# A change to a kernel

A Trainium2 kernel in raw Bass. Each change is traced through the code before it is run; then its result is given, and at the end why.

## The inputs

From the reference program:

~~~python
D_MODEL = 1024
BATCH = 1
SEQ = 512
DEPTH = 1
N_META = 16
ATTN_HEADS = 8
ATTN_HEAD_DIM = 64
ATTN_WIDTH = ATTN_HEADS * ATTN_HEAD_DIM
IDX_HEADS = 8
IDX_HEAD_DIM = 64
IDX_SCALE = (IDX_HEADS ** -0.5) * (IDX_HEAD_DIM ** -0.5)
ATTN_SCALE = ATTN_HEAD_DIM ** -0.5
TOPK_MAX = 256
Q_BLOCK = 128
HGRN_HEADS = 4
HGRN_KEY_DIM = 128
HGRN_VAL_DIM = 128
HGRN_WIDTH = HGRN_HEADS * HGRN_VAL_DIM
CHUNK = 64
MIX_WIDTH = ATTN_WIDTH + HGRN_WIDTH
IN_WIDTH = 4 * ATTN_WIDTH + IDX_HEADS * IDX_HEAD_DIM + IDX_HEAD_DIM + IDX_HEADS + 4 * HGRN_WIDTH
ROPE_THETA = 500000.0
ROPE_FRACTION = 4
EPS = 1e-6
kernel_name = "hymba_dsa_hgrn2_hybrid"
_drawn_inputs = setup_inputs
def setup_inputs(seed: int = 0) -> dict:
    key = jax.random.key(seed)
    ks = jax.random.split(key, 12)
    f32 = jnp.float32
    return {
        "x": jax.random.normal(ks[0], (BATCH, SEQ, D_MODEL), f32),
        "meta_tokens": jax.random.normal(ks[1], (N_META, D_MODEL), f32),
        "mix_norm": 1.0 + 0.05 * jax.random.normal(ks[2], (DEPTH, D_MODEL), f32),
        "w_in": jax.random.normal(ks[3], (DEPTH, D_MODEL, IN_WIDTH), f32) * D_MODEL ** -0.5,
        "idx_k_norm_g": 1.0 + 0.05 * jax.random.normal(ks[4], (DEPTH, IDX_HEAD_DIM), f32),
        "idx_k_norm_b": 0.02 * jax.random.normal(ks[5], (DEPTH, IDX_HEAD_DIM), f32),
        "attn_out_norm": 1.0 + 0.05 * jax.random.normal(ks[6], (DEPTH, ATTN_WIDTH), f32),
        "hgrn_lb_logits": 0.5 * jax.random.normal(ks[7], (DEPTH + 1, HGRN_WIDTH), f32),
        "hgrn_out_norm": 1.0 + 0.05 * jax.random.normal(ks[8], (DEPTH, HGRN_VAL_DIM), f32),
        "w_out": jax.random.normal(ks[9], (DEPTH, MIX_WIDTH, D_MODEL), f32) * MIX_WIDTH ** -0.5,
        "final_norm": 1.0 + 0.05 * jax.random.normal(ks[10], (D_MODEL,), f32),
    }
def setup_inputs(seed=0):
    import zlib
    import numpy as np
    out = dict(_drawn_inputs(seed))
    spreads = {}
    factors = {'attn_out_norm': 3.068, 'hgrn_lb_logits': 2.737, 'hgrn_out_norm': 2.949}
    for name, (base, spread) in spreads.items():
        noise = np.random.default_rng([zlib.crc32(name.encode()), seed]).standard_normal(out[name].shape)
        drawn = base * np.exp(spread * noise) if base else spread * noise
        out[name] = __import__('jax').numpy.asarray(drawn.astype(out[name].dtype))
    for name, factor in factors.items():
        out[name] = (out[name] * factor).astype(out[name].dtype)
    return out
~~~

## The kernel

This version passes the check below. Parts that the changes do not touch are left out, as marked.

~~~python
from contextlib import ExitStack
import numpy as np
import concourse.bass as bass
from concourse import mybir
ACT = mybir.ActivationFunctionType
ALU = mybir.AluOpType
AX = mybir.AxisListType
F32 = mybir.dt.float32
F32R = mybir.dt.float32r
U8 = mybir.dt.uint8
P = 128
SEQ, D, NMETA = 512, 1024, 16
HEADS, HD = 8, 64
AW = HEADS * HD
GH, GK = 4, 128
TILES = SEQ // P
META = TILES
KC = D // P
QUARTERS = 4
KQ = KC // QUARTERS
TOPK = min(256, SEQ // 4)
RAW, RING, PROBS = 3, 6, 4
LEVELS = 7
TOP_OPS = 8
INF_LEVEL = LEVELS
EPS = 1e-6
ATTN_SCALE = HD ** -0.5
IDX_SCALE = (8 ** -0.5) * (64 ** -0.5)
NEG = -1.0e30
TAKEN = -3.0e38
IKW = 72
GROUPS = {
# ... lines 33 to 45 left out
ORDER = list(GROUPS)
def row_chunk(g, k):
    return (k + KC // 2) % KC if g in ("o0", "o1") else k
# ... lines 49 to 57 left out
    after = (u > p).astype(np.float32)
# ... lines 59 to 67 left out
PIECES = 7
BLOCKS = [(0, 64, 64, 128), (0, 32, 32, 64), (64, 96, 96, 128)]
def rope_tables():
    half = HD // 4 // 2
    inv = np.float32(500000.0) ** (-np.arange(half, dtype=np.float32) * np.float32(2.0) / np.float32(2 * half))
    pos = np.zeros((P, TILES + 1), np.float32)
    for t in range(TILES):
        pos[:, t] = NMETA + t * P + np.arange(P)
    pos[:NMETA, META] = np.arange(NMETA)
    ang = (pos[:, :, None] * inv.astype(np.float32)).astype(np.float32)
    cos, sin = np.cos(ang.astype(np.float64)), np.sin(ang.astype(np.float64))
    return (np.concatenate([cos, cos], 2).astype(np.float32), np.concatenate([-sin, sin], 2).astype(np.float32))
def schedule():
    s = []
    def proj(g, i):
        s.append(("proj", g, GROUPS[g][2][i]))
    def weights(g, *qs):
        s.extend(("weights", g, q) for q in qs)
    def group(g, between=None):
        units = GROUPS[g][2]
        nxt = ORDER[ORDER.index(g) + 1] if g != ORDER[-1] else None
        between = between or {}
        for i in range(len(units)):
            if i == max(0, len(units) - 2) and nxt:
                weights(nxt, 0, 1)
            if i == len(units) - 1 and nxt:
                weights(nxt, 2)
            proj(g, i)
            if i == len(units) - 1 and nxt:
                weights(nxt, 3)
            s.extend(between.get(i, []))
    def gates(t, hp, levels):
        return [("gate", t, hp, l) for l in levels]
    def turn(t, hp):
        last = (t, hp) == (TILES - 1, 1)
        nt, nhp = (t, 1) if hp == 0 else (t + 1, 0)
        out = [("piece", t, hp, 0)]
        if hp == 1 and not last:
            out += [("kT", nt)]
        out += [("piece", t, hp, 1), ("piece", t, hp, 2)]
        if last:
            return out + [("piece", t, hp, j) for j in range(3, PIECES)] + [("out", t), ("mixH", t)]
        out += [("decay", nt, nhp, 1)] + [("suffix", t)] * (hp == 1)
        for j in range(3, PIECES):
            out += [("piece", t, hp, j)]
            if j < PIECES - 1:
                out += gates(nt, nhp, [LEVELS + 2 - j])
        out += [("decay", nt, nhp, 0)]
        if hp == 1:
            out += [("out", t)]
        out += gates(nt, nhp, [3, 2, 1, 0])
        if hp == 1:
            out += [("state", t)]
        out += gates(nt, nhp, [INF_LEVEL])
        if hp == 0 and t:
            out += [("mixH", t - 1)]
        return out
    def index(b):
        return [("index", b, h) for h in range(8)]
    def attend(first, last):
        out = []
        for n in range(first, last):
            b, h = divmod(n, HEADS)
            if b < TILES:
                out.append(("probT", b, h))
            ahead, ah = divmod(n + 3, HEADS)
            if ahead < TILES:
                if ah == 0:
                    out.append(("meta", ahead))
                out.append(("score", ahead, ah))
                if ah == HEADS - 1:
                    out.append(("pmeta", ahead))
            if n:
                pb, ph = divmod(n - 1, HEADS)
                if pb < TILES:
                    out.append(("pv", pb, ph))
                if ph == HEADS - 3:
                    out.append(("metaT", pb))
                if ph == HEADS - 1:
                    out.append(("attn", pb))
                if ph == 1 and pb:
                    out.append(("mixA", pb - 1))
                if ph == 2 and pb:
                    out.append(("mixT", pb - 1, 0))
        return out
    rounds = [(kind, r, b) for r in range(TOPK // 8) for kind in ("find", "take") for b in range(1, TILES)]
    def top(n, steps=()):
        out, steps, n = [], list(steps), min(n, len(rounds))
        for i in range(n):
            out.append(rounds.pop(0))
            out += steps[len(steps) * i // n:len(steps) * (i + 1) // n]
        return out + (steps if n == 0 else [])
    s += [("norm", 0), ("hT", 0, 0)]
    weights("hf", 0)
    s += [("hT", 0, 1), ("norm", 1)]
    weights("hf", 1, 2)
    s += [("floor",), ("hT", 1, 0), ("hT", 1, 1)]
    weights("hf", 3)
    s += [("norm", 2)]
    group("hf", {0: [("hT", 2, 0), ("hT", 2, 1), ("norm", 3)],
                 1: [("hT", 3, 0), ("hT", 3, 1), ("norm", META)],
                 2: [("hT", META, 0), ("hT", META, 1)]})
    group("ikw", {0: [("ikT",)]})
    logs = [("log", t) for t in GROUPS["hf"][2]]
    group("iq", {0: [logs[0], ("kiT",), ("ropeT", "iq", 1)],
                 1: [logs[1], ("ropeT", "iq", 2)] + index(1),
                 2: [logs[2], ("ropeT", "iq", 3)] + index(2)[0:4]})
    T = TOP_OPS
    group("hi", {0: [logs[3]] + index(2)[4:], 1: [logs[4]] + index(3)[0:4], 2: index(3)[4:], 3: top(T), 4: top(T)})
    group("hq", {0: top(T, [("suffix", META), ("kT", 0)]), 1: top(T, [("state", META)]),
                 2: top(T, [("decay", 0, 0, 1), ("decay", 0, 0, 0)]),
                 3: top(6, gates(0, 0, [6, 5, 4, 3, 2, 1, 0, INF_LEVEL]))})
    group("hg", {0: top(8, turn(0, 0)), 1: top(6, turn(0, 1)), 2: top(8, turn(1, 0)), 3: top(6, turn(1, 1))})
    group("ag", {0: top(8, turn(2, 0)), 1: top(6, turn(2, 1)), 2: top(8, turn(3, 0)), 3: top(96, turn(3, 1))})
    group("ak", {0: [("ropeT", "ak", META)], 1: [("ropeT", "ak", 0), ("biases",)], 2: [("ropeT", "ak", 1)],
                 3: [("ropeT", "ak", 2)], 4: []})
    group("aq", {0: [("ropeT", "ak", 3)], 1: [("ropeT", "aq", 0)], 2: [("ropeT", "aq", 1)], 3: [("ropeT", "aq", 2)]})
    group("av", {0: [("ropeT", "aq", 3), ("meta", 0), ("score", 0, 0), ("score", 0, 1), ("score", 0, 2)],
                 1: attend(0, 7), 2: attend(7, 13), 3: attend(13, 18) + [("mixT", 0, 1)],
                 4: [("mixT", 1, 1)] + attend(18, 22)})
    group("o0", {0: [("mixT", 2, 1)] + attend(22, 26), 1: [("mixT", 3, 1)] + attend(26, 30),
                 2: attend(30, 33) + [("mixA", 3), ("mixT", 3, 0)]})
    group("o1", {1: [("final", 0)], 2: [("final", 1)], 3: [("final", 2), ("final", 3)]})
    return s
SCHEDULE = schedule()
def fill_before(step, part):
    return {"meta": 4, "kiT": 8, "ropeT": 2, "suffix": 0, "kT": 0, "decay": 0.5, "out": 2, "gate": 0,
            "mixH": 0, "hT": 0, "log": 0, "find": 0, "take": 0}.get(step[0], 1)
def tensor_order():
    order, between = [], []
    for step in SCHEDULE:
        if step[0] == "proj":
            _, g, t = step
            needs = {}
            for i, (s, _) in enumerate(between):
                if s[0] == "hT" and (s[1] == t or g in ("hq", "ikw")) or g in ("o0", "o1") and s == ("mixT", t, 1):
                    needs[0] = i + 1
                if g in ("o0", "o1") and s == ("mixT", t, 0):
                    needs[KC // 2] = i + 1
            first = needs.get(0, 0)
            order += between[:first]
            between = between[first:]
            want = np.cumsum([fill_before(*s) for s in between])
            done = 0
            for k in range(KC):
                while k and done < needs.get(k, 0) - first:
                    order.append(between[done])
                    done += 1
                order.append((step, k))
                while done < len(between) and (k == KC - 1 or want[done] * (KC - 1) <= (k + 1) * want[-1]):
                    order.append(between[done])
                    done += 1
            between = []
        else:
            between.append((step, None))
    early = [(("proj", "o1", 0), k) for k in range(KC // 2)]
    order = [o for o in order if o not in early]
    wait = order.index((("mixT", TILES - 1, 0), None))
    return order[:wait] + early + order[wait:] + between
TENSOR_ORDER = tensor_order()
class Order:
    def __init__(self, keys):
        self.keys = list(keys)
        self.n = {k: i for i, k in enumerate(self.keys)}
        assert len(self.n) == len(self.keys), [k for k in self.keys if self.keys.count(k) > 1][:5]
    def at(self, key):
        return self.n[key] + 1
class Banks:
    def __init__(self, full, free, turns):
        self.full, self.free = full, free
        self.order = Order([k for k, _ in turns])
        self.bank = dict(turns)
        seen = {}
        self.turn = {}
        for k, b in turns:
            self.turn[k] = seen.get(b, 0)
            seen[b] = self.turn[k] + 1
    def wait_free(self, eng, key):
        if self.turn[key]:
            eng.wait_ge(self.free[self.bank[key]], self.turn[key])
    def wait_full(self, eng, key):
        eng.wait_ge(self.full, self.order.at(key))
    def wait_freed(self, eng, key):
        eng.wait_ge(self.free[self.bank[key]], self.turn[key] + 1)
    def freed(self, key):
        return self.free[self.bank[key]]
def units():
    return [s[1:] for s in SCHEDULE if s[0] == "proj"]
def hymba_layer(nc, x, meta_tokens, mix_norm, w_in, idx_g, idx_b, attn_g, lb_logits, hgrn_g, w_out,
                final_g, t_ident, t_cos, t_sin, t_sums, t_after, t_kept, t_causal, out):
    with ExitStack() as ctx:
        def sb(name, shape, dt=F32, where=ctx):
            return where.enter_context(nc.sbuf_tensor(name, shape, dt))
        def sem(name):
            return ctx.enter_context(nc.semaphore(name))
# ... lines 263 to 266 left out
        w_lo = sb("w_lo", [P, RING, KQ, 512], F32R)
        ident = sb("ident", [P, P])
        cos = sb("cos", [P, TILES + 1, 16])
        sin = sb("sin", [P, TILES + 1, 16])
        sums = sb("sums", [P, LEVELS + 1, P], F32R)
        after = sb("after", [P, P], F32R)
        kept = sb("kept", [P, PIECES - 1, P], U8)
        bias = [sb(f"bias{b}", [P, (b + 1) * P]) for b in range(TILES)]
        rows = sb("rows", [P, 2, 512])
        temp = sb("temp", [P, 2, 512])
        mixH = sb("mixH", [P, TILES, 512])
        small = sb("small", [P, 128])
        gcol = sb("gcol", [P, KC])
# ... lines 280 to 298 left out
            kiT = sb("kiT", [P, SEQ], where=r1)
# ... lines 300 to 307 left out
        with ExitStack() as r2:
            g_hi = sb("g_hi", [P, TILES + 1, 512], F32R, where=r2)
            g_lo = sb("g_lo", [P, TILES + 1, 512], F32R, where=r2)
            hk = sb("hk", [P, TILES + 1, 512], where=r2)
            hv = sb("hv", [P, TILES + 1, 512], where=r2)
            hqT = sb("hqT", [P, GH, SEQ], where=r2)
            E = sb("E", [P, LEVELS + 1, 2, P], where=r2)
            q_inf = sb("q_inf", [P, GH, P], where=r2)
            A = sb("A", [P, GH, P], where=r2)
            S = sb("S", [P, GH, GK], where=r2)
            hkT = sb("hkT", [P, GH, P], where=r2)
            k_end = sb("k_end", [P, 512], where=r2)
        with ExitStack() as r2:
            kT = sb("kT", [P, 4, SEQ], where=r2)
            kmT = sb("kmT", [P, 4, 2 * NMETA], where=r2)
            V = sb("V", [P, TILES, 512], where=r2)
# ... lines 324 to 328 left out
            probT = sb("probT", [P, 2, SEQ], where=r2)
# ... lines 330 to 333 left out
        lb, half_span, logits = mixH[:, 0, :], mixH[:, 1, :], mixH[:, 2:4, :]
        middle = lb
        staged = hqT[:, :, :].rearrange("p h t -> p (h t)")
        attn_row, attn_squares = temp[:, 0, :], temp[:, 1, :]
        bank = [ctx.enter_context(nc.psum_tensor(f"bank{i}", [P, 512], F32)) for i in range(8)]
        s_ident, s_staged, s_rot, s_causal = sem("s_ident"), sem("s_staged"), sem("s_rot"), sem("s_causal")
        s_xin = [sem(f"s_xin{t}") for t in range(TILES + 1)]
        s_gb, s_logits, s_idxg, s_gcol = sem("s_gb"), sem("s_logits"), sem("s_idxg"), sem("s_gcol")
        s_raw = [sem(f"s_raw{i}") for i in range(RAW)]
        s_whi, s_wlo_dve, s_wlo_pool, s_wused = sem("s_whi"), sem("s_wlo_dve"), sem("s_wlo_pool"), sem("s_wused")
# ... lines 344 to 346 left out
        s_mhalf, s_lb, s_lbexp = sem("s_mhalf"), sem("s_lb"), sem("s_lbexp")
        s_tanh, s_pv, s_pmsub, s_pmexp, s_iqw = sem("s_tanh"), sem("s_pv"), sem("s_pmsub"), sem("s_pmexp"), sem("s_iqw")
        s_fk, s_ghi, s_glo = sem("s_fk"), sem("s_ghi"), sem("s_glo")
# ... lines 350 to 366 left out
        full = {n: sem(f"{n}_full") for n in ("pj", "tr", "sd", "mi")}
        free = {n: {b: sem(f"{n}_free{b}") for b in bs}
                for n, bs in (("pj", (0, 1)), ("tr", (2, 3)), ("sd", (4, 5)), ("mi", (6, 7)))}
        def of(*kinds):
            return [s for s in SCHEDULE if s[0] in kinds]
        pj = Banks(full["pj"], free["pj"], [(u, i % 2) for i, u in enumerate(units())])
# ... lines 373 to 389 left out
            if s[0] in ("out", "attn"):
                mi_turns.append((s, 7))
        mi = Banks(full["mi"], free["mi"], mi_turns)
        quarters = Order([s[1:] for s in of("weights")])
        def lo_on_pool(n):
            g, q = quarters.keys[n]
            return q % 2 == 1 if g == "hf" else q % 2 == 0 if g in ("ikw", "iq") else g not in ("o0", "o1")
        lo_pool = Order([k for i, k in enumerate(quarters.keys) if lo_on_pool(i)])
        lo_dve = Order([k for i, k in enumerate(quarters.keys) if not lo_on_pool(i)])
        used = Order([k for k in quarters.keys if k[1] != QUARTERS - 1])
        def wait_lo(eng, key):
            if key in lo_pool.n:
                eng.wait_ge(s_wlo_pool, lo_pool.at(key))
            else:
                eng.wait_ge(s_wlo_dve, lo_dve.at(key))
        def wait_slot_used(eng, n):
            if n >= RING:
                g, q = quarters.keys[n - RING]
                if q == QUARTERS - 1:
                    pj.wait_full(eng, (g, GROUPS[g][2][-1]))
                else:
                    eng.wait_ge(s_wused, used.at((g, q)))
        norms = Order([s[1] for s in of("norm")])
# ... lines 413 to 421 left out
        gates = Order([s[1:] for s in of("gate")])
# ... lines 423 to 433 left out
        yunits = Order([u for u in units() if u[0] in ("o0", "o1")])
        def rows_of(t):
            return NMETA if t == META else P
        def cols_of(t):
            return slice(SEQ, SEQ + NMETA) if t == META else slice(t * P, (t + 1) * P)
        def temp_of(u):
            return temp[0:(rows_of(u[1]) if u[0] == "hf" else P), temps.n[u] % 2, :]
        def f_of(t):
            if t == META:
                return k_end[0:NMETA, :]
            return E[:, :, :, :].rearrange("p l h t -> p (l h t)")[:, t * 512:(t + 1) * 512]
        def wait_temp(eng, u):
            n = temps.n[u]
            if n < 2:
                return
            old = temps.keys[n - 2]
            if old[0] == "hf":
                eng.wait_ge(s_fk, hfs.at(old[1]))
            else:
                pj.wait_freed(eng, old)
        def heads_of(ap, n=HEADS):
            return ap.rearrange("p (h d) -> p h d", h=n)
        block = ctx.enter_context(nc.Block())
        @block.sync
        def _(sp):
            def load_x(t):
                r = rows_of(t)
                n = norms.n[t]
                if n >= 3:
                    tr.wait_full(sp, ("hT", norms.keys[n - 3], 1))
                src = meta_tokens if t == META else x[0, t * P:(t + 1) * P, :]
                sp.dma_start(x_t[0:r, n % 3, :], src).then_inc(s_xin[t], 16)
            def load_w(n):
                g, q = quarters.keys[n]
                c0, width, _ = GROUPS[g]
                w = w_out[0] if g in ("o0", "o1") else w_in[0]
                k0 = row_chunk(g, q * KQ)
                src = w[k0 * P:(k0 + KQ) * P, c0:c0 + width]
                if n >= RAW:
                    wait_lo(sp, quarters.keys[n - RAW])
                sp.dma_start(w_raw[:, n % RAW, :, 0:width], src.rearrange("(k p) c -> p k c", p=P))\
                    .then_inc(s_raw[n % RAW], 16)
            load_x(0)
            load_w(0)
            load_w(1)
            load_x(1)
            load_w(2)
            load_x(2)
            load_w(3)
            load_x(3)
            load_w(4)
            load_x(META)
            for n in range(5, len(quarters.keys)):
                load_w(n)
                if quarters.keys[n] == ("o0", 0):
                    pj.wait_freed(sp, ("av", META))
                    sp.wait_ge(s_vzero, 2)
                    for h in range(HEADS):
                        sp.dma_start(V_meta[h * NMETA:(h + 1) * NMETA, h * HD:(h + 1) * HD],
                                     v_row[:, h * HD:(h + 1) * HD]).then_inc(s_vm, 16)
                    sp.dma_start(fb[:], final_g.rearrange("(o c) -> o c", o=1).broadcast_to([P, D])).then_inc(s_fb, 16)
                if quarters.keys[n] == ("ikw", 3):
                    tr.wait_full(sp, ("hT", META, 1))
                    sp.dma_start(idx_gb[:, 0, :], idx_g[0:1, :].broadcast_to([P, 64])).then_inc(s_idxg, 16)
                    sp.dma_start(idx_gb[:, 1, :], idx_b[0:1, :].broadcast_to([P, 64])).then_inc(s_idxg, 16)
                if quarters.keys[n] == ("o0", 3):
                    sp.wait_ge(s_mixH, 4)
                    for t in range(TILES):
                        sp.dma_start(y[:, t, :], x[0, t * P:(t + 1) * P, :]).then_inc(s_xres[t], 16)
            for t in range(TILES):
                sp.wait_ge(s_fin, t + 1)
                sp.dma_start(out[0, t * P:(t + 1) * P, :], y[:, t, :]).then_inc(s_out, 16)
            sp.wait_ge(s_out, 16 * TILES)
        @block.gpsimd
        def _(pool):
            steps = [0]
            def link(ins):
                steps[0] += 1
                ins.then_inc(s_p, 1)
                pool.wait_ge(s_p, steps[0])
            def rstd(dst, src, scale, done, r=P, eps=EPS):
                link(pool.tensor_scalar(dst, src, scale, eps, ALU.mult, ALU.add))
                pool.tensor_tensor(dst, dst, mhalf[0:r, 0:dst.shape[1]], ALU.pow).then_inc(done, 1)
            link(pool.memset(mhalf, -0.5))
            pool.memset(A[:, :, :], 0.0).then_inc(s_azero, 1)
            for step in SCHEDULE:
# ... lines 520 to 526 left out
                if kind == "norm":
                    t = step[1]
                    r = rows_of(t)
                    pool.wait_ge(s_sq, norms.at(t))
                    rstd(rs_x[0:r, t:t + 1], sq_x[0:r, t:t + 1], 1.0 / D, s_rstd, r)
                elif kind == "weights" and step[1:] in lo_pool.n:
# ... lines 533 to 544 left out
                elif kind == "proj" and step[1:] == ("ak", META):
                    sd.wait_full(pool, ("decay", 3, 1, 0, 1))
                    pool.memset(kmT[:, :, :], 0.0).then_inc(s_vzero, 1)
                    tr.wait_full(pool, ("kT", 3))
                    pool.wait_ge(s_X, gates.at((3, 1, INF_LEVEL)))
                    pool.wait_ge(s_kend, suffixes.at(2))
                    mi.wait_full(pool, ("out", 3))
# ... lines 552 to 560 left out
        def _(act):
            steps = [0]
            def link(ins):
                steps[0] += 1
                ins.then_inc(s_a, 1)
                act.wait_ge(s_a, steps[0])
            act.dma_start(gb[:], mix_norm[0:1, :].broadcast_to([P, D])).then_inc(s_gb, 16)
            act.dma_start(ident[:], t_ident).then_inc(s_ident, 16)
            def load_tables():
                act.dma_start(logits, lb_logits.rearrange("(o a) c -> o a c", o=1).broadcast_to([P, 2, 512]))\
                    .then_inc(s_logits, 16)
                act.dma_start(staged[:, 0:1024], t_sums).then_inc(s_staged, 16)
                act.dma_start(staged[:, 1024:1152], t_after).then_inc(s_staged, 16)
                act.dma_start(staged[:, 1152:1152 + 6 * P], t_kept.rearrange("p j t -> p (j t)")).then_inc(s_staged, 16)
                act.dma_start(cos[:], t_cos).then_inc(s_rot, 16)
                act.dma_start(sin[:], t_sin).then_inc(s_rot, 16)
                act.dma_start(bias[0][:], t_causal).then_inc(s_causal, 16)
                act.dma_start(gcol[:, 0:4], attn_g.rearrange("o (k p) -> p (o k)", p=P),
                              allow_slow_non_contiguous=True).then_inc(s_gcol, 16)
                for k in range(4, 8):
                    act.dma_start(gcol[:, k:k + 1], hgrn_g.rearrange("o (k p) -> p (o k)", p=P),
                                  allow_slow_non_contiguous=True).then_inc(s_gcol, 16)
            def weights_hi(g, q):
                n = quarters.n[(g, q)]
                width = GROUPS[g][1]
                wait_slot_used(act, n)
                act.wait_ge(s_raw[n % RAW], 16 * (n // RAW + 1))
                if g in ("o0", "o1"):
                    act.wait_ge(s_gcol, 80)
                    for j in range(KQ):
                        k = row_chunk(g, q * KQ + j)
                        ins = act.activation(w_hi[:, n % RING, j, :], w_raw[:, n % RAW, j, :], ACT.Copy,
                                             scale=gcol[:, k:k + 1])
                else:
                    ins = act.activation(w_hi[:, n % RING, :, 0:width], w_raw[:, n % RAW, :, 0:width], ACT.Copy)
                ins.then_inc(s_whi, 1)
            def unit(g, t):
# ... lines 598 to 602 left out
                if g in ("hf", "hq", "hg", "ag"):
                    wait_temp(act, u)
                    pj.wait_full(act, u)
                    ins = act.activation(temp_of(u), src[0:r, :], ACT.Tanh, scale=0.5)
                    ins.then_inc(pj.freed(u) if g == "hf" else s_tanh, 1)
                elif g == "hi":
                    pj.wait_full(act, u)
# ... lines 610 to 615 left out
                elif g == "ikw":
                    pj.wait_full(act, u)
                    act.activation(ikT[0:IKW, :], src[0:IKW, :], ACT.Copy).then_inc(pj.freed(u), 1)
                else:
                    n = ropes.n[u]
                    if n >= 2:
                        tr.wait_full(act, ("ropeT",) + ropes.keys[n - 2])
                    pj.wait_full(act, u)
                    act.activation(rows[0:r, n % 2, :], src[0:r, :], ACT.Copy).then_inc(pj.freed(u), 1)
            for step in SCHEDULE:
                kind = step[0]
                if kind == "norm":
                    t = step[1]
                    r = rows_of(t)
                    act.wait_ge(s_xin[t], 16)
                    if norms.n[t]:
                        act.wait_ge(s_sq, norms.n[t])
                    act.activation(rows[0:r, :, :].rearrange("p a b -> p (a b)"), x_t[0:r, norms.n[t] % 3, :],
                                   ACT.Square, accum_out=sq_x[0:r, t:t + 1]).then_inc(s_sq, 1)
                    if norms.n[t] == 1:
                        load_tables()
                elif kind == "floor":
                    act.wait_ge(s_lbexp, 1)
                    act.activation(logits, logits, ACT.Exp).then_inc(s_lb, 1)
                elif kind == "hT":
                    _, t, half = step
                    r = rows_of(t)
                    b = bank[tr.bank[step]]
# ... lines 644 to 650 left out
                elif kind == "log":
                    t = step[1]
                    r = rows_of(t)
                    if hfs.n[t] == 0:
                        act.wait_ge(s_staged, 48)
                        act.activation(sums[:, :, :].rearrange("p l t -> p (l t)"), staged[:, 0:1024], ACT.Copy)
                        act.activation(after[:], staged[:, 1024:1152], ACT.Copy)
                    act.wait_ge(s_fk, hfs.at(t))
                    link(act.activation(f_of(t), f_of(t), ACT.Ln))
                    act.activation(g_hi[0:r, t, :], f_of(t), ACT.Copy).then_inc(s_ghi, 1)
                elif kind == "ikT":
                    tr.wait_full(act, step)
                    act.activation(ik_row[:, :, :], bank[tr.bank[step]][:, 0:TILES * IKW]
                                   .rearrange("p (t c) -> p t c", t=TILES), ACT.Copy).then_inc(tr.freed(step), 1)
                elif kind == "kiT":
                    tr.wait_full(act, step)
                    act.activation(kiT[:, :], bank[tr.bank[step]][:, :], ACT.Copy).then_inc(tr.freed(step), 1)
                elif kind == "ropeT":
                    _, g, t = step
# ... lines 670 to 757 left out
                elif kind == "metaT":
                    tr.wait_full(act, step)
                    if step[1]:
                        mi.wait_full(act, ("attn", step[1] - 1))
                    act.activation(pmT[:, :], bank[tr.bank[step]][:, 0:P], ACT.Copy).then_inc(tr.freed(step), 1)
                elif kind == "attn":
# ... lines 764 to 771 left out
                elif kind == "final":
                    t = step[1]
                    pj.wait_freed(act, ("o1", t))
                    if finals.n[t]:
                        act.wait_ge(s_ysq, finals.n[t])
# ... lines 777 to 779 left out
        def _(dve):
            steps = [0]
            def mark(ins):
                steps[0] += 1
                ins.then_inc(s_v, 1)
                return steps[0]
            def link(ins):
                dve.wait_ge(s_v, mark(ins))
            def over_heads(ap, n=HEADS, d=HD):
                return ap.rearrange("p (h o) -> p h o", o=1).broadcast_to([P, n, d])
            def rope(rot, rot_swapped, c, sn, tmp):
                mark(dve.tensor_tensor(tmp, rot_swapped, sn, ALU.mult))
                dve.wait_ge(s_v, steps[0])
                link(dve.tensor_tensor(rot, rot, c, ALU.mult))
                return dve.tensor_tensor(rot, rot, tmp, ALU.add)
            def silu(u, dst):
                z = temp_of(u)
                dve.wait_ge(s_tanh, silus.at(u))
                dve.scalar_tensor_tensor(out=dst, in0=z, scalar=1.0, in1=bank[pj.bank[u]][:, :], op0=ALU.add,
                                         op1=ALU.mult).then_inc(pj.freed(u), 1)
            def floors():
                dve.wait_ge(s_logits, 16)
                link(dve.tensor_tensor(lb, logits[:, 0, :], logits[:, 1, :], ALU.max))
                link(dve.tensor_tensor(logits[:, 0, :], logits[:, 0, :], lb, ALU.subtract))
                dve.tensor_tensor(logits[:, 1, :], logits[:, 1, :], lb, ALU.subtract).then_inc(s_lbexp, 1)
                dve.wait_ge(s_lb, 1)
                link(dve.tensor_tensor(half_span, logits[:, 0, :], logits[:, 1, :], ALU.add))
                link(dve.reciprocal(half_span, half_span))
                link(dve.tensor_tensor(lb, logits[:, 0, :], half_span, ALU.mult))
                link(dve.tensor_scalar(half_span, lb, -0.5, 0.5, ALU.mult, ALU.add))
                link(dve.tensor_tensor(middle, lb, half_span, ALU.add))
            last_round = {}
            for step in SCHEDULE:
                kind = step[0]
                if kind == "norm":
                    t = step[1]
                    r = rows_of(t)
                    xt = x_t[0:r, norms.n[t] % 3, :]
                    if norms.n[t] == 0:
                        dve.wait_ge(s_gb, 16)
                    dve.wait_ge(s_rstd, norms.at(t))
                    dve.scalar_tensor_tensor(out=xt, in0=xt, scalar=rs_x[0:r, t:t + 1], in1=gb[0:r, :],
                                             op0=ALU.mult, op1=ALU.mult).then_inc(s_xn, 1)
                elif kind == "floor":
                    floors()
                elif kind == "hT" or kind == "mixT":
                    _, t, half = step
                    r = rows_of(t)
                    if kind == "hT":
                        dve.wait_ge(s_hhi, hTs.at(step))
                    else:
                        dve.wait_ge(s_mhi, mixTs.at(step[1:]))
                    at = (slice(None), slice(4 * half, 4 * half + 4), cols_of(t))
                    dve.tensor_tensor(hT_lo[at], bank[tr.bank[step]][:, :].rearrange("p (k t) -> p k t", k=4)[:, :, 0:r],
                                      hT_hi[at].bitcast(F32), ALU.subtract).then_inc(tr.freed(step), 1)
                elif kind == "weights" and step[1:] in lo_dve.n:
                    g, q = step[1:]
# ... lines 837 to 845 left out
                                                           op0=ALU.mult, op1=ALU.subtract)
                        else:
                            ins = dve.tensor_tensor(w_lo[slot], raw, hi, ALU.subtract)
                    ins.then_inc(s_wlo_dve, 1)
                elif kind == "proj":
                    g, t = u = step[1:]
                    if g == "hf":
                        r = rows_of(t)
                        z = temp_of(u)
                        pj.wait_freed(dve, u)
                        link(dve.tensor_tensor(z, z, half_span[0:r, :], ALU.mult))
                        link(dve.tensor_tensor(f_of(t), z, middle[0:r, :], ALU.add))
                        dve.tensor_scalar(hk[0:r, t, :], f_of(t), -1.0, 1.0, ALU.mult, ALU.add).then_inc(s_fk, 1)
                    elif g == "hq":
                        silu(u, hqT[:, t, :])
                    elif g == "hg":
                        silu(u, mixH[:, t, :])
                    elif g == "ag":
                        silu(u, mixA[:, t, :])
                    elif g in ("iq", "ak", "aq"):
# ... lines 866 to 876 left out
                    elif g in ("o0", "o1"):
                        half = int(g == "o1")
                        pj.wait_full(dve, u)
                        if not half:
                            dve.wait_ge(s_xres[t], 16)
                        yt = y[:, t, half * 512:(half + 1) * 512]
                        dve.tensor_tensor(yt, yt, bank[pj.bank[u]][:, :], ALU.add).then_inc(pj.freed(u), 1)
                elif kind == "ikT":
                    dve.wait_ge(s_staged, 48)
                    dve.tensor_copy(kept[:, :, :].rearrange("p j t -> p (j t)"), staged[:, 1152:1152 + 6 * P])\
                        .then_inc(s_kept, 1)
                    dve.wait_ge(s_rot, 32)
                    dve.wait_ge(s_causal, 16)
                    tr.wait_freed(dve, step)
                    key, two, sq = ik_row[:, :, 0:64], ik_two[:, :, 0, :], ik_two[:, :, 1, :]
# ... lines 892 to 895 left out
                    link(dve.tensor_tensor(sq, two, two, ALU.mult))
                    dve.tensor_reduce(ik_var, sq, AX.X, ALU.add).then_inc(s_ikvar, 1)
                    link(dve.tensor_scalar(idxw[:, :, :], ik_row[:, :, 64:72], IDX_SCALE, None, ALU.mult))
                    dve.wait_ge(s_ikrs, 1)
# ... lines 900 to 911 left out
                elif kind == "index":
# ... lines 913 to 917 left out
                    if h == 0:
                        dve.tensor_scalar(bias[b][:, :], rel[:, n % 2, 0:w], wgt, None, ALU.mult).then_inc(s_acc, 1)
                    else:
                        dve.wait_ge(s_acc, n)
                        dve.scalar_tensor_tensor(out=bias[b][:, :], in0=rel[:, n % 2, 0:w], scalar=wgt, in1=bias[b][:, :],
                                                 op0=ALU.mult, op1=ALU.add).then_inc(s_acc, 1)
                    if h == 7:
                        dve.wait_ge(s_acc, n + 1)
# ... lines 926 to 953 left out
                        def halves(ap):
                            return ap.rearrange("p h (b two m) -> p h b two m", two=2, m=1 << l)
# ... lines 956 to 1052 left out
            def transposes(step, sources, width=P):
                b = bank[tr.bank[step]]
                tr.wait_free(pe, step)
                for i, src in enumerate(sources):
                    r, c = src.shape
                    ins = pe.transpose(b[0:c, width * i:width * i + r], src, ident[0:r, 0:r])
                ins.then_inc(full["tr"], 1)
# ... lines 1060 to 1249 left out
def program(nc, arrays, out_shape):
    aps = []
    for name, a in arrays.items():
        aps.append(nc.dram_tensor(name, a.shape, mybir.dt.from_np(a.dtype), kind="ExternalInput").ap())
    aps.append(nc.dram_tensor("out_0_dram", out_shape, F32, kind="ExternalOutput").ap())
    hymba_layer(nc, *aps)
_INS = ["x", "meta_tokens", "mix_norm", "w_in", "idx_k_norm_g", "idx_k_norm_b", "attn_out_norm",
# ... lines 1257 to 1262 left out
    sums, after, kept = level_tables()
    cos, sin = rope_tables()
# ... lines 1265 to 1271 left out
~~~

## The check

Each version is built for the chip and then run in the instruction-level simulator with its race detector on. The run must end, and the outputs must be finite and agree with the reference within bounds. A version can fail by a data race, a semaphore race, a deadlock, NaN or inf, wrong values, a read of memory that it has not written, or a refusal by the build. The simulator fills memory that was never written with NaN and refuses most reads of bytes that still belong to an earlier tile.

## Change 1, to the kernel above

~~~diff
--- before.py
+++ after.py
@@ -21,7 +21,7 @@
 TOPK = min(256, SEQ // 4)
 RAW, RING, PROBS = 3, 6, 4
 LEVELS = 7
-TOP_OPS = 8
+TOP_OPS = 9
 INF_LEVEL = LEVELS
 EPS = 1e-6
 ATTN_SCALE = HD ** -0.5
@@ -86,15 +86,16 @@
     def group(g, between=None):
         units = GROUPS[g][2]
         nxt = ORDER[ORDER.index(g) + 1] if g != ORDER[-1] else None
-        between = between or {}
+        between, last = between or {}, len(s)
         for i in range(len(units)):
             if i == max(0, len(units) - 2) and nxt:
                 weights(nxt, 0, 1)
             if i == len(units) - 1 and nxt:
-                weights(nxt, 2)
+                n = len(s) - last
+                s.insert(last + (n * 2 // 3 if i else n), ("weights", nxt, 2))
+                s.append(("weights", nxt, 3))
             proj(g, i)
-            if i == len(units) - 1 and nxt:
-                weights(nxt, 3)
+            last = len(s)
             s.extend(between.get(i, []))
     def gates(t, hp, levels):
         return [("gate", t, hp, l) for l in levels]
@@ -161,12 +162,12 @@
     weights("hf", 0)
     s += [("hT", 0, 1), ("norm", 1)]
     weights("hf", 1, 2)
-    s += [("floor",), ("hT", 1, 0), ("hT", 1, 1)]
+    s += [("hT", 1, 0), ("hT", 1, 1), ("norm", 2), ("floor", 0)]
     weights("hf", 3)
-    s += [("norm", 2)]
-    group("hf", {0: [("hT", 2, 0), ("hT", 2, 1), ("norm", 3)],
-                 1: [("hT", 3, 0), ("hT", 3, 1), ("norm", META)],
-                 2: [("hT", META, 0), ("hT", META, 1)]})
+    group("hf", {0: [("hT", 2, 0), ("hT", 2, 1), ("norm", 3), ("floor", 1)],
+                 1: [("hT", 3, 0), ("hT", 3, 1), ("gate f", 0), ("norm", META)],
+                 2: [("gate f", 1), ("hT", META, 0), ("hT", META, 1)], 3: [("gate f", 2), ("gate f", 3)],
+                 4: [("gate f", META)]})
     group("ikw", {0: [("ikT",)]})
     logs = [("log", t) for t in GROUPS["hf"][2]]
     group("iq", {0: [logs[0], ("kiT",), ("ropeT", "iq", 1)],
@@ -176,12 +177,12 @@
     group("hi", {0: [logs[3]] + index(2)[4:], 1: [logs[4]] + index(3)[0:4], 2: index(3)[4:], 3: top(T), 4: top(T)})
     group("hq", {0: top(T, [("suffix", META), ("kT", 0)]), 1: top(T, [("state", META)]),
                  2: top(T, [("decay", 0, 0, 1), ("decay", 0, 0, 0)]),
-                 3: top(6, gates(0, 0, [6, 5, 4, 3, 2, 1, 0, INF_LEVEL]))})
-    group("hg", {0: top(8, turn(0, 0)), 1: top(6, turn(0, 1)), 2: top(8, turn(1, 0)), 3: top(6, turn(1, 1))})
-    group("ag", {0: top(8, turn(2, 0)), 1: top(6, turn(2, 1)), 2: top(8, turn(3, 0)), 3: top(96, turn(3, 1))})
-    group("ak", {0: [("ropeT", "ak", META)], 1: [("ropeT", "ak", 0), ("biases",)], 2: [("ropeT", "ak", 1)],
-                 3: [("ropeT", "ak", 2)], 4: []})
-    group("aq", {0: [("ropeT", "ak", 3)], 1: [("ropeT", "aq", 0)], 2: [("ropeT", "aq", 1)], 3: [("ropeT", "aq", 2)]})
+                 3: top(T, gates(0, 0, [6, 5, 4, 3, 2, 1, 0, INF_LEVEL]))})
+    group("hg", {0: turn(0, 0), 1: turn(0, 1), 2: turn(1, 0), 3: turn(1, 1)})
+    group("ag", {0: turn(2, 0), 1: turn(2, 1), 2: turn(3, 0), 3: turn(3, 1)})
+    group("ak", {0: top(T) + [("ropeT", "ak", META)], 1: top(T) + [("ropeT", "ak", 0)],
+                 2: top(T) + [("ropeT", "ak", 1)], 3: top(T) + [("ropeT", "ak", 2)], 4: top(96)})
+    group("aq", {0: [("biases",), ("ropeT", "ak", 3)], 1: [("ropeT", "aq", 0)], 2: [("ropeT", "aq", 1)], 3: [("ropeT", "aq", 2)]})
     group("av", {0: [("ropeT", "aq", 3), ("meta", 0), ("score", 0, 0), ("score", 0, 1), ("score", 0, 2)],
                  1: attend(0, 7), 2: attend(7, 13), 3: attend(13, 18) + [("mixT", 0, 1)],
                  4: [("mixT", 1, 1)] + attend(18, 22)})
@@ -191,8 +192,8 @@
     return s
 SCHEDULE = schedule()
 def fill_before(step, part):
-    return {"meta": 4, "kiT": 8, "ropeT": 2, "suffix": 0, "kT": 0, "decay": 0.5, "out": 2, "gate": 0,
-            "mixH": 0, "hT": 0, "log": 0, "find": 0, "take": 0}.get(step[0], 1)
+    return {"meta": 4, "kiT": 8, "ropeT": 2, "out": 2, "decay": 0.5, "piece": 1, "state": 1, "index": 1, "score": 1,
+            "probT": 1, "pv": 1, "metaT": 1, "attn": 1, "mixT": 1, "ikT": 1}.get(step[0], 0)
 def tensor_order():
     order, between = [], []
     for step in SCHEDULE:
@@ -393,7 +394,7 @@
         quarters = Order([s[1:] for s in of("weights")])
         def lo_on_pool(n):
             g, q = quarters.keys[n]
-            return q % 2 == 1 if g == "hf" else q % 2 == 0 if g in ("ikw", "iq") else g not in ("o0", "o1")
+            return q == 1 if g == "hf" else q % 2 == 0 if g in ("ikw", "iq") else g not in ("o0", "o1")
         lo_pool = Order([k for i, k in enumerate(quarters.keys) if lo_on_pool(i)])
         lo_dve = Order([k for i, k in enumerate(quarters.keys) if not lo_on_pool(i)])
         used = Order([k for k in quarters.keys if k[1] != QUARTERS - 1])
@@ -473,14 +474,29 @@
                     wait_lo(sp, quarters.keys[n - RAW])
                 sp.dma_start(w_raw[:, n % RAW, :, 0:width], src.rearrange("(k p) c -> p k c", p=P))\
                     .then_inc(s_raw[n % RAW], 16)
+            def load_tables():
+                sp.dma_start(staged[:, 0:1024], t_sums).then_inc(s_staged, 16)
+                sp.dma_start(staged[:, 1024:1152], t_after).then_inc(s_staged, 16)
+                sp.dma_start(staged[:, 1152:1152 + 6 * P], t_kept.rearrange("p j t -> p (j t)")).then_inc(s_staged, 16)
+                sp.dma_start(cos[:], t_cos).then_inc(s_rot, 16)
+                sp.dma_start(sin[:], t_sin).then_inc(s_rot, 16)
+                sp.dma_start(bias[0][:], t_causal).then_inc(s_causal, 16)
+                sp.dma_start(gcol[:, 0:4], attn_g.rearrange("o (k p) -> p (o k)", p=P),
+                              allow_slow_non_contiguous=True).then_inc(s_gcol, 16)
+                for k in range(4, 8):
+                    sp.dma_start(gcol[:, k:k + 1], hgrn_g.rearrange("o (k p) -> p (o k)", p=P),
+                                  allow_slow_non_contiguous=True).then_inc(s_gcol, 16)
             load_x(0)
             load_w(0)
             load_w(1)
             load_x(1)
             load_w(2)
             load_x(2)
+            sp.dma_start(logits, lb_logits.rearrange("(o a) c -> o a c", o=1).broadcast_to([P, 2, 512]))\
+                .then_inc(s_logits, 16)
             load_w(3)
             load_x(3)
+            load_tables()
             load_w(4)
             load_x(META)
             for n in range(5, len(quarters.keys)):
@@ -566,20 +582,6 @@
                 act.wait_ge(s_a, steps[0])
             act.dma_start(gb[:], mix_norm[0:1, :].broadcast_to([P, D])).then_inc(s_gb, 16)
             act.dma_start(ident[:], t_ident).then_inc(s_ident, 16)
-            def load_tables():
-                act.dma_start(logits, lb_logits.rearrange("(o a) c -> o a c", o=1).broadcast_to([P, 2, 512]))\
-                    .then_inc(s_logits, 16)
-                act.dma_start(staged[:, 0:1024], t_sums).then_inc(s_staged, 16)
-                act.dma_start(staged[:, 1024:1152], t_after).then_inc(s_staged, 16)
-                act.dma_start(staged[:, 1152:1152 + 6 * P], t_kept.rearrange("p j t -> p (j t)")).then_inc(s_staged, 16)
-                act.dma_start(cos[:], t_cos).then_inc(s_rot, 16)
-                act.dma_start(sin[:], t_sin).then_inc(s_rot, 16)
-                act.dma_start(bias[0][:], t_causal).then_inc(s_causal, 16)
-                act.dma_start(gcol[:, 0:4], attn_g.rearrange("o (k p) -> p (o k)", p=P),
-                              allow_slow_non_contiguous=True).then_inc(s_gcol, 16)
-                for k in range(4, 8):
-                    act.dma_start(gcol[:, k:k + 1], hgrn_g.rearrange("o (k p) -> p (o k)", p=P),
-                                  allow_slow_non_contiguous=True).then_inc(s_gcol, 16)
             def weights_hi(g, q):
                 n = quarters.n[(g, q)]
                 width = GROUPS[g][1]
@@ -632,9 +634,7 @@
                         act.wait_ge(s_sq, norms.n[t])
                     act.activation(rows[0:r, :, :].rearrange("p a b -> p (a b)"), x_t[0:r, norms.n[t] % 3, :],
                                    ACT.Square, accum_out=sq_x[0:r, t:t + 1]).then_inc(s_sq, 1)
-                    if norms.n[t] == 1:
-                        load_tables()
-                elif kind == "floor":
+                elif kind == "floor" and step[1] == 0:
                     act.wait_ge(s_lbexp, 1)
                     act.activation(logits, logits, ACT.Exp).then_inc(s_lb, 1)
                 elif kind == "hT":
@@ -797,17 +797,6 @@
                 dve.wait_ge(s_tanh, silus.at(u))
                 dve.scalar_tensor_tensor(out=dst, in0=z, scalar=1.0, in1=bank[pj.bank[u]][:, :], op0=ALU.add,
                                          op1=ALU.mult).then_inc(pj.freed(u), 1)
-            def floors():
-                dve.wait_ge(s_logits, 16)
-                link(dve.tensor_tensor(lb, logits[:, 0, :], logits[:, 1, :], ALU.max))
-                link(dve.tensor_tensor(logits[:, 0, :], logits[:, 0, :], lb, ALU.subtract))
-                dve.tensor_tensor(logits[:, 1, :], logits[:, 1, :], lb, ALU.subtract).then_inc(s_lbexp, 1)
-                dve.wait_ge(s_lb, 1)
-                link(dve.tensor_tensor(half_span, logits[:, 0, :], logits[:, 1, :], ALU.add))
-                link(dve.reciprocal(half_span, half_span))
-                link(dve.tensor_tensor(lb, logits[:, 0, :], half_span, ALU.mult))
-                link(dve.tensor_scalar(half_span, lb, -0.5, 0.5, ALU.mult, ALU.add))
-                link(dve.tensor_tensor(middle, lb, half_span, ALU.add))
             last_round = {}
             for step in SCHEDULE:
                 kind = step[0]
@@ -820,8 +809,18 @@
                     dve.wait_ge(s_rstd, norms.at(t))
                     dve.scalar_tensor_tensor(out=xt, in0=xt, scalar=rs_x[0:r, t:t + 1], in1=gb[0:r, :],
                                              op0=ALU.mult, op1=ALU.mult).then_inc(s_xn, 1)
+                elif kind == "floor" and step[1] == 0:
+                    dve.wait_ge(s_logits, 16)
+                    link(dve.tensor_tensor(lb, logits[:, 0, :], logits[:, 1, :], ALU.max))
+                    link(dve.tensor_tensor(logits[:, 0, :], logits[:, 0, :], lb, ALU.subtract))
+                    dve.tensor_tensor(logits[:, 1, :], logits[:, 1, :], lb, ALU.subtract).then_inc(s_lbexp, 1)
                 elif kind == "floor":
-                    floors()
+                    dve.wait_ge(s_lb, 1)
+                    link(dve.tensor_tensor(half_span, logits[:, 0, :], logits[:, 1, :], ALU.add))
+                    link(dve.reciprocal(half_span, half_span))
+                    link(dve.tensor_tensor(lb, logits[:, 0, :], half_span, ALU.mult))
+                    link(dve.tensor_scalar(half_span, lb, -0.5, 0.5, ALU.mult, ALU.add))
+                    link(dve.tensor_tensor(middle, lb, half_span, ALU.add))
                 elif kind == "hT" or kind == "mixT":
                     _, t, half = step
                     r = rows_of(t)
@@ -849,14 +848,7 @@
                     ins.then_inc(s_wlo_dve, 1)
                 elif kind == "proj":
                     g, t = u = step[1:]
-                    if g == "hf":
-                        r = rows_of(t)
-                        z = temp_of(u)
-                        pj.wait_freed(dve, u)
-                        link(dve.tensor_tensor(z, z, half_span[0:r, :], ALU.mult))
-                        link(dve.tensor_tensor(f_of(t), z, middle[0:r, :], ALU.add))
-                        dve.tensor_scalar(hk[0:r, t, :], f_of(t), -1.0, 1.0, ALU.mult, ALU.add).then_inc(s_fk, 1)
-                    elif g == "hq":
+                    if g == "hq":
                         silu(u, hqT[:, t, :])
                     elif g == "hg":
                         silu(u, mixH[:, t, :])
@@ -881,6 +873,14 @@
                             dve.wait_ge(s_xres[t], 16)
                         yt = y[:, t, half * 512:(half + 1) * 512]
                         dve.tensor_tensor(yt, yt, bank[pj.bank[u]][:, :], ALU.add).then_inc(pj.freed(u), 1)
+                elif kind == "gate f":
+                    t = step[1]
+                    r = rows_of(t)
+                    z = temp_of(("hf", t))
+                    pj.wait_freed(dve, ("hf", t))
+                    link(dve.tensor_tensor(z, z, half_span[0:r, :], ALU.mult))
+                    link(dve.tensor_tensor(f_of(t), z, middle[0:r, :], ALU.add))
+                    dve.tensor_scalar(hk[0:r, t, :], f_of(t), -1.0, 1.0, ALU.mult, ALU.add).then_inc(s_fk, 1)
                 elif kind == "ikT":
                     dve.wait_ge(s_staged, 48)
                     dve.tensor_copy(kept[:, :, :].rearrange("p j t -> p (j t)"), staged[:, 1152:1152 + 6 * P])\
~~~

### Trace

**Step 1. The diff, in order.**
- `TOP_OPS` 8 to 9: `find`/`take` per slot, on `bias[1..3]`.
- `group`: quarter 2 of the next group goes two thirds into the last gap, quarter 3 before the last `proj` (`w_hi`, `w_lo`, `w_raw`, `s_wused`).
- Start: `norm 2` earlier; `floor` split in two; `gate f` split from `proj hf` (`temp`, `E`, `hk`, `s_fk`).
- `hg`/`ag` lose `top`; `ak` gains it; `biases` moves to `aq` gap 0.
- `fill_before`: default 0 instead of 1 (PE order).
- `lo_on_pool`: hf quarter 3 goes to DVE.
- Table DMAs move from the ACT queue to SP (`staged`, `cos`, `sin`, `bias[0]`, `gcol`, `logits`).
- ACT and DVE handlers for `floor`; DVE `gate f`.

**Step 2. Top rounds.** `rounds` holds 16 x 2 x 3 = 96 entries. Old use: 16 + 24 + 6 + 28 + 22. New: hi 18, hq 36, ak 0 to 3 36, `top(96)` takes the last 6. All 96 are used, in unchanged order, so each `find` stays before its `take`. `biases` follows the `aq` unit-0 `proj`, whose `rope` runs `dve.wait_ge(s_v, steps[0])`, covering every earlier marked instruction. The first reader, `score` in `av`, is later. The bodies of `find`, `take` and `biases` are left out; the printed buffers of the first `r2` scope contain no top-k scratch that `kT` could overlay.

**Step 3. Quarter order.** Is it still 0,1,2,3? With five units, 0 and 1 are appended before unit 3's `proj`, 2 is inserted at or after `last` (past that `proj`), and 3 is appended. For a single unit (`ikw`), `i` is 0, n = 2, and the insertion is at `last + 2`, after 0 and 1. Order holds, so `quarters`, `lo_pool` and `lo_dve` agree with issue order.

**Step 4. Can the earlier weights deadlock?** `wait_slot_used` waits on n - 6. Quarter 2 of the next group waits on quarter 0 of the current group, and quarter 3 on quarter 1. Both are released by PE inside the current group's last `proj`, after k = 1 and k = 3 if `s_wused` rises per quarter (that line is left out). ACT therefore waits mid-gap for PE to pass k = 1. PE would be stuck only if a gap step it performs before k = 1 needs ACT work past the insertion. After k = 0 PE takes steps with `want * 7 <= want[-1]`.
- hf: gap `gate f 2`, weights, `gate f 3`. No PE work. n = 6 waits on (hf,0). `hT META` lies in the previous gap; bank 0 was freed by ACT's hf 2. PE proceeds.
- ikw: iq 2 (n = 10) waits on (ikw,0), iq 3 (n = 11) on (ikw,1). PE's ikw unit takes bank 1, freed by hf 3, with its weights already prepared. Proceeds.
- iq: gap `log`, `ropeT`, eight `index`; insertion at 20//3 = 6. Total weight 10; after k = 0 only `want <= 1.43`, the log. k = 1 runs, then `ropeT`. Index 4 comes at k = 4, long after release.
- hi: only top steps, total 0, all placed after k = 0; none belongs to PE by the printed lines.

**Step 5. The later groups.**
- hq: eleven steps with decays at 0.5 and 1.0; 0.5 x 7 = 3.5 > 1, so none precedes k = 1.
- hg and ag: `turn(1,0)` has 18 steps, weight 8, insertion at 12, after the second decay. Before k = 1 PE takes only piece 0. The zero-weight gates after the second decay come at `want` 8, which is k = 6.
- ak: zeros, then `ropeT` with 2, placed at k = 6.
- av: `attend(13,18)` + `mixT`, total 22; only `probT(1,5)` precedes k = 1.
- o0: `probT36, pv35, metaT3, probT37, pv36, pv37, attn3, mixA3, mixT30`, insertion at 6, total 8; before k = 1 only `probT36`. `needs[4]` forces `mixT(3,0)` before k = 4, after k = 3, so o1 quarter 3's wait on (o0,1) is met. The four early `o1` chunks use quarters 0 and 1 of o1, prepared before the `(o0,2)` unit. No cycle.

**Step 6. Raw loads.** Does SP starve this? Quarter n waits for `wait_lo` of n - 3. For n = 6 that is (hf,3), now DVE's, issued before the hf group. For n = 10, (ikw,3), on DVE before hf META. For n = 15, (hi,0) on Pool. SP's `pj.wait_freed(sp, ("av", META))` concerns a unit whose place in `av` is left out, but V_meta is used by `attn` from gap 2, so it is likely early. Closes as far as printed.

**Step 7. SP tables.** `logits` is issued before `load_w(3)`, which waits for (hf,0) lo. DVE does (hf,0) before `floor 0`, and `floor 0` before (hf,3). No loop. `load_tables` has no waits. Totals are 48, 32, 16 and 5 x 16 = 80, and the waits `s_staged, 48`, `s_rot, 32`, `s_causal, 16`, `s_gcol, 80` ask for exactly those. The Trainium skill's DMA page says only the full increment means landed data, whatever order DMAs finish in; these are full totals. SP may issue these plain copies as ACT could.

**Step 8. The floor split.** `floor 0` links `lb` and `logits[:,0]`; the last subtract raises `s_lbexp`, after which ACT does Exp and raises `s_lb`. Both engines run `floor 0` at the same point. `floor 1` waits `s_lb` and links every dependent step, so `half_span` and `middle` are complete before `gate f 0`. The Trainium skill's VectorE page warns that same-engine read-after-write needs a semaphore; the links supply it. `mixH` is next written by `silu` in hg.

**Step 9. `temp` with deferred gates.** Slots alternate: 0,1,0,1,0. ACT's hf 2 waits `s_fk` of hf 0; `gate f 0` is in gap 1, before unit 2. hf 3 waits `gate f 1` in gap 2; META waits `gate f 2` in gap 3. Is there a circular wait? `gate f t` needs only ACT's unit t through `pj.wait_freed`, always earlier. Gate order matches unit order, so the `s_fk` counts hold. hq reuse waits on hf 3 and META. `f_of(3)` ends at column 2048, the size of `E`. `log` waits `s_fk`, and PE's bank reuse does not touch `temp`.

**Step 10. Norm and Pool.** `norm 2` uses x slot 2, loaded without a wait; `load_x(3)` waits `hT(0,1)`. `norm` order stays 0,1,2,3,META. hf lo: Pool has quarter 1 only and DVE 0, 2, 3; `wait_lo` follows the derived orders. The `gate f` name matches none of the printed branches for other engines, and `of("gate")` compares exactly.

**Step 11. Weighing.** No fault found. The riskiest new access is the ACT wait for `s_wused` in mid-gap, closed by the interleave condition `want[done] * (KC - 1) <= (k + 1) * want[-1]`, which lets PE reach k = 1 first. The next is `temp` reuse, closed by `eng.wait_ge(s_fk, hfs.at(old[1]))`. Residual risk lies in the left-out top-k, `biases` and PE code. The forecast is a pass.

Verdict before the run: it passes the check (chance of passing: 82 in 100).

### Result

The version passed the check.

## Why change 1 passed

A near version failed with a data race:

~~~text
RaceCondition: Single-core race (core 0)
READ(w_lo) without proper synchronization with prior op WRITE(w_lo) which is Pool instruction #22, but this READ is only synchronized with Pool instructions through #21.
Prior Instruction I-226 :  PL TensorTensor wait:S[s_whi]>=10 out=[dt.float32r@w_lo_set+3072:[[6144, 128], [1, 1024]]] in=[dt.float32@w_raw_set:[[3072, 128], [1, 1024]], dt.float32@w_hi_set+3072:[[6144, 128], [1, 1024]]] op=AluOpType.subtract  update:S[s_wlo_pool]++1
[cut]
~~~

From that version to this one:

~~~diff
--- before.py
+++ after.py
@@ -93,5 +93,5 @@
             if i == len(units) - 1 and nxt:
                 n = len(s) - last
-                s.insert(last + n * 2 // 3, ("weights", nxt, 2))
+                s.insert(last + (n * 2 // 3 if i else n), ("weights", nxt, 2))
                 s.append(("weights", nxt, 3))
             proj(g, i)
~~~

The easiest place to break is the one-unit group `ikw`. There `last` is set before quarters 0 and 1 of `iq` are appended, so n is 2. The line `s.insert(last + (n * 2 // 3 if i else n), ("weights", nxt, 2))` has i = 0 and inserts at `last + 2`, giving 0, 1, 2, 3. The near version's `last + n * 2 // 3` gives `last + 1`, hence 0, 2, 1, 3. Groups with several units set `last` after the earlier `proj`, so they are safe in both versions.

The message fits. With the wrong order (iq, 2) is number 9: its Pool subtract waits `s_whi` >= 10 and writes slot 9 % 6 = 3, element offset 3 x 1024 = 3072, as printed. (iq, 2) is Pool's and (iq, 1) is DVE's under `q % 2 == 0`. A reader that takes slot 3 for quarter 1 waits on `s_wlo_dve` and holds Pool only through the earlier quarter, #21. That reader is likely the PE projection, whose lines are left out. The rule comes from code and message: schedule order fixes ring slots and semaphore counts, so it must equal the order in which quarters are consumed.

On a chip. No chip run of this version is shown, and a pass in the simulator leaves that open.

The trace in hindsight. The forecast was right. Step 3 decided it: "n = 2, and the insertion is at `last + 2`, after 0 and 1", which is exactly the point where the near version differs. Step 11 nevertheless ranked the mid-gap `s_wused` wait as riskiest and left this line out. Recounting the 96 top rounds, the 18 steps of `turn(1,0)` with weight 8, the totals 10, 22 and 8, the `n - 3` and `n - 6` waits and the DMA totals gives the same values. Steps 2, 4, 5 and 6 leaned on left-out lines: the top-k bodies, the `s_wused` increments and the place of `("av", META)`. The run settles those doubts for the simulator only.

To carry over. When a change inserts ring-buffer steps at a computed index, work the index for the shortest group, here one unit, and check that the resulting order still matches the order in which the slots are read.
